# A change to a kernel

A Trainium2 kernel in Tile. Each change is traced through the code before it is run; then its result is given, and at the end why.

## The inputs

From the reference program:

~~~python
D_MODEL = 1024
BATCH = 1
SEQ = 512
DEPTH = 2
A_HEADS = 8
A_HEAD_DIM = 64
A_WIDTH = A_HEADS * A_HEAD_DIM
A_DECAY_LORA = 64
A_ICLR_LORA = 64
A_GATE_LORA = 128
A_GN_EPS = 64e-5
A_SIZES = (A_WIDTH, A_WIDTH, A_WIDTH, A_DECAY_LORA, A_ICLR_LORA, A_GATE_LORA)
A_COLS = sum(A_SIZES)
B_HEADS = 4
B_KEY_DIM = 64
B_VAL_DIM = 128
B_KEY_WIDTH = B_HEADS * B_KEY_DIM
B_VAL_WIDTH = B_HEADS * B_VAL_DIM
B_GATE_LORA = 16
B_GATE_TAU = 16.0
B_CHUNK = 64
B_NORM_EPS = 1e-5
B_SIZES = (B_KEY_WIDTH, B_KEY_WIDTH, B_VAL_WIDTH, B_VAL_WIDTH, B_GATE_LORA)
B_COLS = sum(B_SIZES)
EVEN_COLS = A_COLS + B_COLS
EVEN_OUT = A_WIDTH + B_VAL_WIDTH
C_HEADS = 8
C_HEAD_DIM = 128
C_WIDTH = C_HEADS * C_HEAD_DIM
C_IDX_HEADS = 4
C_IDX_DIM = 64
C_INDEX_TOPK = 256
C_QBLOCK = 128
C_SIZES = (C_WIDTH, C_HEAD_DIM, C_HEAD_DIM, C_IDX_HEADS * C_IDX_DIM, C_IDX_DIM, C_IDX_HEADS)
ODD_COLS = sum(C_SIZES)
ROPE_THETA = 10000.0
N_EXPERTS = 16
N_GROUPS = 4
TOP_K = 2
D_EXPERT = 256
LN_EPS = 1e-5
~~~

The reference program's inputs, by name, type and shape:

~~~text
x: float32 [1, 512, 1024]
w_in_even: float32 [1, 1024, 3344]
a_mu: float32 [1, 1792]
a_w0: float32 [1, 512]
a_w2: float32 [1, 64, 512]
a_a0: float32 [1, 512]
a_a2: float32 [1, 64, 512]
a_g2: float32 [1, 128, 512]
a_kk_scale: float32 [1, 512]
a_ka_scale: float32 [1, 512]
a_r_k: float32 [1, 8, 64]
a_gn_g: float32 [1, 512]
a_gn_b: float32 [1, 512]
b_gate_w2: float32 [1, 16, 256]
b_gate_b: float32 [1, 256]
b_norm_g: float32 [1, 512]
w_out_even: float32 [1, 1024, 1024]
w_in_odd: float32 [1, 1024, 1604]
c_ik_ln_g: float32 [1, 64]
c_ik_ln_b: float32 [1, 64]
w_out_odd: float32 [1, 1024, 1024]
ln1_g: float32 [2, 1024]
ln1_b: float32 [2, 1024]
ln2_g: float32 [2, 1024]
ln2_b: float32 [2, 1024]
router_w: float32 [1024, 16]
router_bias: float32 [16]
exp_w_gate: float32 [2, 16, 1024, 256]
exp_w_up: float32 [2, 16, 1024, 256]
exp_w_down: float32 [2, 16, 256, 1024]
~~~

## The kernel

This version passes the check below. Parts that the changes do not touch are left out, as marked.

~~~python
import math
from contextlib import ExitStack
import numpy as np
import concourse.bass as bass
import concourse.tile as tile
from concourse import mybir
from concourse._compat import with_exitstack
F32 = mybir.dt.float32
F32R = mybir.dt.float32r
I32 = mybir.dt.int32
BF16 = mybir.dt.bfloat16
AF = mybir.ActivationFunctionType
ALU = mybir.AluOpType
AX = mybir.AxisListType
PSUM = bass.MemoryType.PSUM
DRAM = bass.MemoryType.DRAM
P = 128
T = 512
# ... lines 19 to 29 stand in the diff
LN_EPS = 1e-5
PC_MU, PC_W0, PC_A0, PC_KK, PC_KA, PC_RK, PC_GNG, PC_GNB, PC_GB, PC_NG = 0, 14, 18, 22, 26, 30, 34, 38, 42, 44
NPRM = 48
# ... lines 33 to 38 left out
def split_hi_lo(nc, hi, lo, src):
    return (nc.scalar.copy(hi, src),
            nc.vector.tensor_tensor(lo, src, hi.bitcast(F32), op=ALU.subtract))
# ... lines 42 to 44 left out
    nc.tensor.matmul(out, al, bh, start=False, stop=stop)
def layer0_mixers(tc, k, I, dbg):
    nc = tc.nc
# ... lines 48 to 55 stand in the diff
        NV1, NV2, NSM, NSV, NCH = 13, 4, 3, 2, 1
        prm = cst.tile([P, NPRM], F32, name="prm")
        nc.sync.dma_start(prm, I["prm"])
# ... lines 59 to 62 left out
        xh = xp.tile([P, KC, T], F32R, name="xh", tag="xh")
        xl = xp.tile([P, KC, T], F32R, name="xl", tag="xl")
        first = k.w.get(I["w0"][0], cut=2)
        for c in range(KC):
            xr = vp.tile([P, T], F32, name="xr", tag="v", bufs=NV1)
            nc.sync.dma_start(xr, I["xT"][c * P:(c + 1) * P, :])
            split_hi_lo(nc, xh[:, c], xl[:, c], xr)
        def proj_cm(blk, ncol=P):
            wh, wl = (z[:, 0:KC * ncol].rearrange("p (k c) -> p k c", k=KC)
                      for z in (k.w.get(I["w0x"] if ncol < P else I["w0"][blk], KC * ncol) if blk else first))
            o = ps.tile([P, T], F32, name="pj", tag="pj", bufs=2)
            for c in range(KC):
                mm3(nc, o[:ncol], wh[:, c, :ncol], wl[:, c, :ncol], xh[:, c], xl[:, c], c == 0, c == KC - 1)
            return o
        def shifted(blk, dst):
            o = proj_cm(blk)
            tmp = pm.tile([P, T + 1], F32, name="shtmp", tag="shtmp")
            nc.gpsimd.memset(tmp[:, 0:1], 0.0)
            nc.scalar.activation(tmp[:, 1:T + 1], o, AF.Copy, scale=col(PC_MU, blk))
            nc.vector.scalar_tensor_tensor(dst, o, mcol(PC_MU, blk), tmp[:, 0:T], op0=ALU.mult, op1=ALU.add)
        xwa = pm.tile([P, T], F32, name="xwa", tag="xwa", bufs=1)
        shifted(0, xwa)
        xg = pm.tile([P, T], F32, name="xg", tag="xg", bufs=1)
        shifted(1, xg)
        if dbg:
            dbg("pm_xwa", xwa); dbg("pm_xg", xg)
# ... lines 89 to 96 left out
        rst = cload("c_rst", [P, T])
# ... lines 98 to 105 left out
        nc.scalar.activation(xg, xg, AF.Sigmoid)
        V = lambda name: vp.tile([P, T], F32, name=name, tag="v", bufs=NV1)
        V2 = lambda name: v2p.tile([P, T], F32, name=name, tag="v2", bufs=NV2)
        SM = lambda name, shape=(P, T): ps.tile(list(shape), F32, name=name, tag="sm", bufs=NSM)
        SV = lambda name, shape=(P, T): ps.tile(list(shape), F32, name=name, tag="sv", bufs=NSV)
        tt, stt, ts = nc.vector.tensor_tensor, nc.vector.scalar_tensor_tensor, nc.vector.tensor_scalar
# ... lines 112 to 118 left out
        def spread(small, n, V=V, SM=SM, eng=nc.gpsimd):
            w = V("sprd").rearrange("p (i e d) -> p i e d", i=NT, e=n)
            eng.tensor_copy(w, small.unsqueeze(3).to_broadcast([P, NT, n, P // n]))
            o = SM("sp")
            for i in range(NT):
# ... lines 124 to 129 stand in the diff
            nc.scalar.activation(sg, zp, AF.Sigmoid, bias=col(PC_W0, p))
            ap_ = SM("ap")
            mm(ap_, wa2[64:128, p * P:(p + 1) * P], xwa[64:128], start=True, stop=True)
# ... lines 133 to 148 left out
            pp = rp.tile([P, 8, 65], F32, name="pp", tag="pp")
# ... lines 150 to 156 left out
            ar = rp.tile([P, NT, 2, P], F32, name="ar", tag="ar")
# ... lines 158 to 184 left out
            AQ = rp.tile([P, 8, 256], F32, name="AQ", tag="AQ")
            R = rp.tile([P, NT, 2, P], F32, name="R", tag="R")
            TK = rp.tile([P, NT, 3, P], F32, name="TK", tag="TK")
# ... lines 188 to 242 left out
        def rwkv_solve(d):
            p, AQ, R, TK, xbd, ar, pp, yks, bon = (d[n] for n in ("p", "AQ", "R", "TK", "xbd", "ar", "pp", "yks", "bon"))
            U = sp.tile([P, NT, 2, P], F32, name="U", tag="U")
            for e in range(2):
# ... lines 247 to 259 left out
                z2 = SV("z2", (P, NT, P))
# ... lines 261 to 298 left out
            yp = SV("yp")
# ... lines 300 to 396 left out
        def gla_out():
# ... lines 398 to 404 left out
            for h in range(4):
# ... lines 406 to 413 left out
                if dbg:
                    dbg(f"yb{h}", k.y[:, 4 + h])
        st = [None] * 4
        for tok in L0_ORDER.split():
            if tok[0] == "p":
                st[int(tok[1])] = rwkv_pair(int(tok[1]))
            elif tok[0] == "s":
                rwkv_solve(st[int(tok[1])])
            elif tok[0] == "h":
                gla_heads(int(tok[1]))
            elif tok == "v":
                gla_v()
            elif tok == "c":
                k.constants(V)
            elif tok == "w":
                es2.close()
# ... lines 430 to 432 left out
def behind(tc, a, b, wait=False):
    c, r = mybir.DependencyClass, mybir.DependencyReason
    info = mybir.DependencyInfo(c.Sync, r.DATA) if wait else mybir.DependencyInfo(c.NoSync, r.DATA)
# ... lines 436 to 454 stand in the diff
            if self.flight and len(self.loads) >= self.flight:
                behind(self.tc, ld, self.loads[-self.flight], wait=True)
            self.loads.append(ld)
# ... lines 458 to 464 stand in the diff
    v = pool.tile(shape, F32, name=tag + "v", tag=tag + "v")
    nc.vector.tensor_scalar(v, src, scale, eps, op0=ALU.mult, op1=ALU.add)
# ... lines 467 to 479 left out
    for hf in range(2):
# ... lines 481 to 490 left out
def ln_root(nc, sm, mv, v, y, _=None):
# ... lines 492 to 496 left out
def out_proj_ln(tc, k, L, sm, hp, proj, g, b, order):
    nc = tc.nc
    gw, gs, bw = k.gw[L]
    stt = nc.vector.scalar_tensor_tensor
    B, R, HT, LG = {}, {}, {}, {}
# ... lines 502 to 506 left out
    def turn(i, hf):
        if hf == 0:
            HT[i] = hp.tile([P, KC, P], F32, name="hT", tag="hT")
        tp = k.ps.tile([P, 4, P], F32, name="htp", tag="sm", bufs=3)
        for c in range(4):
            cc = hf * 4 + c
            nc.tensor.transpose(tp[:, c], k.h[:, i, cc * P:(cc + 1) * P], k.ident)
        k.turned = nc.scalar.copy(HT[i][:, hf * 4:hf * 4 + 4], tp)
# ... lines 515 to 520 left out
        R[i] = ln_root(nc, sm, *m)
# ... lines 522 to 524 left out
        k.late = [nc.scalar.activation(t, k.eps, AF.Sigmoid)]
# ... lines 526 to 541 left out
    def rest():
# ... lines 543 to 555 left out
        def late():
# ... lines 557 to 559 left out
    before = None
    for i, hf in order:
# ... lines 562 to 587 left out
    for L in range(2):
# ... lines 589 to 597 left out
def route(nc, k, rp, sm, hp, lg, rest, dbg=None):
    tt, stt, ts = nc.vector.tensor_tensor, nc.vector.scalar_tensor_tensor, nc.vector.tensor_scalar
    R = lambda name, *sh, dt=F32: sm.tile([P] + list(sh), dt, name=name, bufs=1)
    K = lambda name, *sh, dt=F32: k.rp.tile([P] + list(sh), dt, name=name, tag=name)
# ... lines 602 to 607 left out
    pr = R("rpr", 16, 6)
# ... lines 609 to 611 left out
    gs = R("rgs", NT, 4)
    nc.vector.tensor_reduce(gs.rearrange("p i g -> p (i g)"), pr, axis=AX.X, op=ALU.max)
    gm, ing = R("rgm", NT, 1), R("ring", NT, 4)
    nc.vector.tensor_reduce(gm, gs, axis=AX.X, op=ALU.max)
    tt(ing, gs, gm.to_broadcast([P, NT, 4]), op=ALU.is_equal)
    tt(ing, ing, k.desc[:, None, 12:16].to_broadcast([P, NT, 4]), op=ALU.mult)
    nc.vector.tensor_reduce(gm, ing, axis=AX.X, op=ALU.max)
    tt(ing, ing, gm.to_broadcast([P, NT, 4]), op=ALU.not_equal)
    selm = R("rselm", NT, 16)
# ... lines 621 to 623 left out
    m8, r2, r1 = R("rm8", NT, 8), R("rr2", NT, 16), R("rr1", NT, 16)
# ... lines 625 to 629 left out
    M = R("rM", NT, 16, dt=BF16)
    ts(M, r2, BIG, None, op0=ALU.is_equal)
    cum = k.ps.tile([P, NT + 1, 16], F32, name="cum", tag="ch", bufs=1)
    for i in range(NT + 1):
        for j in range(min(i + 1, NT)):
            nc.tensor.matmul(cum[:, i], k.tri if j == i else k.ones, M[:, j], start=j == 0, stop=j == min(i, NT - 1))
# ... lines 636 to 639 left out
    OH = R("roh", 2, NT, 16)
    ts(OH[:, 0], r1, BIG, None, op0=ALU.is_equal)
    stt(OH[:, 1], r2, BIG, OH[:, 0], op0=ALU.is_equal, op1=ALU.subtract)
    L = K("rL", 2, NT, 3, 16, dt=F32R)
    tt(L[:, :, :, 0], OH, k.tok1.unsqueeze(3).to_broadcast([P, 2, NT, 16]), op=ALU.mult)
# ... lines 645 to 651 stand in the diff
    def lists(a, b):
        for n in range(8):
            nc.tensor.matmul(lst[:, a:b].rearrange("p a e -> p (a e)"), E[:, n // NT, n % NT],
                             L[:, n // NT, n % NT, a:b].rearrange("p a e -> p (a e)"), start=n == 0, stop=n == 7)
    lists(0, 1)
    tgt = K("rtgt", 16, dt=I32)
    ts(tgt, lst[:, 0], 1024.0, None, op0=ALU.add)
    gv, den, gf = R("rgv", 2, NT, 1), R("rden", NT, 1), R("rgf", 2, NT, 16)
    tt(tmp, s[:, None].to_broadcast([P, 2, NT, 16]), OH, op=ALU.mult)
    nc.vector.tensor_reduce(gv, tmp, axis=AX.X, op=ALU.add)
    tt(den, gv[:, 0], gv[:, 1], op=ALU.add)
    ts(den, den, ALPHA, None, op0=ALU.mult)
# ... lines 664 to 666 left out
    nc.scalar.copy(L[:, :, :, 1], gf)
    tt(L[:, :, :, 2], gf, L[:, :, :, 1].bitcast(F32), op=ALU.subtract)
    lists(1, 3)
    dl = K("rdl", NT, 2)
    for i in range(NT):
        ts(dl[:, i], lst[:, 0, 14:16], 1024.0 - P * i, None, op0=ALU.add)
    gate = K("rgate", 16)
    nc.scalar.copy(gate, lst[:, 1])
    tt(gate, gate, lst[:, 2], op=ALU.add)
    cnt = K("rcnt", 16)
    nc.vector.tensor_copy(cnt, cum[:, NT])
    mxc = R("rmxc", 1)
    nc.vector.tensor_reduce(mxc, cnt, axis=AX.X, op=ALU.max)
    ovf = K("rovf", 1, dt=I32)
    k.late.append(ts(ovf, mxc, 128.0, None, op0=ALU.is_gt))
    k.route = (rk, L, cnt, ovf, tgt, gate, dl)
    if dbg:
        dbg("r_gate", gate)
def overflow_lists(nc, k, rp):
    tt, stt, ts = nc.vector.tensor_tensor, nc.vector.scalar_tensor_tensor, nc.vector.tensor_scalar
    rk, Lr, cnt = k.route[:3]
    R = lambda name, *sh, dt=F32: rp.tile([P] + list(sh), dt, name=name)
    LB = R("oLB", 2, 3, 16)
    fl = R("ofl", 3, 16)
    for b in range(3):
        lst = k.ps.tile([P, 3, 16], F32, name="olst", tag="sm", bufs=3)
        n_ = 0
        for q in range(2):
            for i in range(NT):
                d = rp.tile([P, 1], F32, name="od", tag="od", bufs=2)
                ts(d, rk[:, q, i], -128.0 * (b + 1), None, op0=ALU.add)
                e_ = rp.tile([P, P], F32R, name="re", tag="re", bufs=2)
                ts(e_, k.iota, d, None, op0=ALU.is_equal)
# ... lines 700 to 704 left out
        ts(fl[:, b], cnt, 128.0 * (b + 1), None, op0=ALU.is_gt)
    f48 = fl.rearrange("p b e -> p (b e)")
    zero, inc, oh = R("ozero", 48), R("oinc", 48), R("ooh", 48)
    nc.vector.memset(zero, 0.0)
    nc.vector.tensor_tensor_scan(inc, f48, zero, 0.0, op0=ALU.add, op1=ALU.add)
    ecol = R("oecol", 3, 16)
    ts(ecol, k.desc[:, None, :].to_broadcast([P, 3, 16]), -1.0, 16.0, op0=ALU.mult, op1=ALU.add)
    tmp = R("otmp", 48)
    V = R("oV", 3, 7)
    srcs = [LB[:, 0].rearrange("p b e -> p (b e)"), LB[:, 1].rearrange("p b e -> p (b e)"), ecol.rearrange("p b e -> p (b e)")]
    for n in range(7):
        stt(oh, inc, float(n + 1), f48, op0=ALU.is_equal, op1=ALU.mult)
        for j, v in enumerate(srcs):
            tt(tmp, v, oh, op=ALU.mult)
            nc.vector.tensor_reduce(V[:, j, n:n + 1], tmp, axis=AX.X, op=ALU.add)
    tgt, ex = R("otgt", 7, dt=I32), R("oex", 7, dt=I32)
    ts(tgt, V[:, 0], 1024.0, None, op0=ALU.add)
    nc.vector.tensor_copy(ex, V[:, 2])
    return tgt, V[:, 1], ex
def overflow_block(nc, k, I, L, xp, hp, yp, xg, tgt, gate, ex, n):
    tt, stt = nc.vector.tensor_tensor, nc.vector.scalar_tensor_tensor
    e = nc.sync.value_load(ex[0:1, n:n + 1], min_val=0, max_val=15)
    nc.gpsimd.indirect_dma_start(out=xg, out_offset=None, in_=k.hD,
                                 in_offset=bass.IndirectOffsetOnAxis(ap=tgt[:, n:n + 1], axis=0),
                                 bounds_check=T - 1, oob_is_err=False)
    xT = xp.tile([P, KC, P], F32, name="oxT", tag="xgh")
    for hf in range(2):
        tp = k.ps.tile([P, 4, P], F32, name="oxtp", tag="sm", bufs=3)
        for c in range(4):
            cc = hf * 4 + c
            nc.tensor.transpose(tp[:, c], xg[:, cc * P:(cc + 1) * P], k.ident)
        nc.scalar.copy(xT[:, hf * 4:hf * 4 + 4], tp)
    gu = k.ps.tile([P, 512], F32, name="ogu", tag="pj", bufs=2)
    for j in range(4):
        w = xp.tile([P, 1024], F32, name="ow", tag="xgl")
        nc.sync.dma_start(w, I["wgu"][L, bass.ds(e, 1), :, j * 1024:(j + 1) * 1024].rearrange("o p c -> (o p) c"))
        for c2 in range(2):
            c = 2 * j + c2
            nc.tensor.matmul(gu, xT[:, c], w[:, c2 * 512:c2 * 512 + 512], start=c == 0, stop=c == KC - 1)
    sg = hp.tile([P, 256], F32, name="osg", tag="sg")
    nc.scalar.activation(sg, gu[:, 0:256], AF.Sigmoid)
    tt(sg, gu[:, 0:256], sg, op=ALU.mult)
    hh = hp.tile([P, 256], F32, name="ohh", tag="ohh", bufs=1)
    stt(hh, sg, gate[:, n:n + 1], gu[:, 256:512], op0=ALU.mult, op1=ALU.mult)
    tp = k.ps.tile([P, 2, P], F32, name="ohtp", tag="sm", bufs=3)
    for f in range(2):
        nc.tensor.transpose(tp[:, f], hh[:, f * P:(f + 1) * P], k.ident)
    ht = hp.tile([P, 2, P], F32, name="oht", tag="hth")
    nc.scalar.copy(ht, tp)
    wd = []
    for f in range(2):
        w = xp.tile([P, 1024], F32, name="ow", tag="xgl")
        nc.sync.dma_start(w, I["wdn"][L, bass.ds(e, 1), f].rearrange("o p c -> (o p) c"))
        wd.append(w)
    ys = yp.tile([P, D], F32, name="oys", tag="ys")
    for hf in range(2):
        cs = slice(hf * 512, hf * 512 + 512)
        yo = k.ps.tile([P, 512], F32, name="oyo", tag="sv", bufs=2)
        for f in range(2):
            nc.tensor.matmul(yo, ht[:, f], wd[f][:, cs], start=f == 0, stop=f == 1)
        nc.scalar.copy(ys[:, cs], yo)
    nc.gpsimd.indirect_dma_start(out=k.Y, out_offset=bass.IndirectOffsetOnAxis(ap=tgt[:, n:n + 1], axis=0),
                                 in_=ys, in_offset=None, bounds_check=T - 1, oob_is_err=False, compute_op=ALU.add)
def moe_ln(tc, k, I, L, w, xgp, xgs, tail, dbg):
    nc = tc.nc
    tt, stt = nc.vector.tensor_tensor, nc.vector.scalar_tensor_tensor
    with ExitStack() as es:
        pool = lambda name, bufs=1, **kw: es.enter_context(tc.tile_pool(name=f"{name}{L}", bufs=bufs, reuse_waits="tile", **kw))
        yp, rp, hp, xp = pool("my", 2), pool("mr"), pool("mh", 2), pool("mx", 2)
        tgt, gate, dl = k.route[4:]
        X, H = {}, {}
        def gather(e):
            xg = xgs[e % 3]
            nc.gpsimd.indirect_dma_start(out=xg, out_offset=None, in_=k.hD,
                                         in_offset=bass.IndirectOffsetOnAxis(ap=tgt[:, e:e + 1], axis=0),
                                         bounds_check=T - 1, oob_is_err=False)
            xh = xp.tile([P, KC, P], F32R, name="xgh", tag="xgh")
            xl = xp.tile([P, KC, P], F32R, name="xgl", tag="xgl")
            for hf in range(2):
                tp = k.ps.tile([P, 4, P], F32, name="xtp", tag="sm", bufs=3)
                for c in range(4):
                    cc = hf * 4 + c
# ... lines 787 to 799 stand in the diff
                    mm3(nc, gu, xh[:, c], xl[:, c], wh[:, cs], wl[:, cs], c == 0, c == KC - 1)
            sg = hp.tile([P, 256], F32, name="sg", tag="sg")
            nc.scalar.activation(sg, gu[:, 0:256], AF.Sigmoid)
            tt(sg, gu[:, 0:256], sg, op=ALU.mult)
            hh = hp.tile([P, 256], F32, name="hh", tag="hh")
            stt(hh, sg, gate[:, e:e + 1], gu[:, 256:512], op0=ALU.mult, op1=ALU.mult)
            H[e] = hh
        def hid_t(e):
            hh = H.pop(e)
# ... lines 809 to 811 left out
            hth = hp.tile([P, 2, P], F32R, name="hth", tag="hth")
            htl = hp.tile([P, 2, P], F32R, name="htl", tag="htl")
            split_hi_lo(nc, hth, htl, tp)
            H[e] = hth, htl
        def down(e):
# ... lines 817 to 823 stand in the diff
                cs = slice(hf * 512, hf * 512 + 512)
                yo = k.ps.tile([P, 512], F32, name="yo", tag="sv", bufs=2)
                for f in range(2):
                    mm3(nc, yo, hth[:, f], htl[:, f], wd[f][0][:, cs], wd[f][1][:, cs], f == 0, f == 1)
                if e >= 14:
                    split_hi_lo(nc, ys[0][:, cs], ys[1][:, cs], yo)
                else:
                    nc.scalar.copy(ys[:, cs], yo)
            if e >= 14:
                Y.append(ys)
                return
            nc.gpsimd.indirect_dma_start(out=k.Y, out_offset=bass.IndirectOffsetOnAxis(ap=tgt[:, e:e + 1], axis=0),
                                         in_=ys, in_offset=None, bounds_check=T - 1, oob_is_err=False, compute_op=ALU.add)
        Y = []
        def further():
            ov = nc.values_load(k.route[3][0:1, 0:1], min_val=0, max_val=1)
            with tc.If(ov > 0):
# ... lines 841 to 865 stand in the diff
        Z = [zp.tile([P, D], F32, name="z", tag="tl") for _ in range(NT)]
        for i in range(NT):
            ld = nc.sync.dma_start(Z[i], k.Y[i * P:(i + 1) * P, :])
        g, b = xgs[1], xgs[2]
        for v, n in ((g, "ln2g"), (b, "ln2b")):
            k.last_load = nc.sync.dma_start(v, I[n][L:L + 1, :].partition_broadcast(P))
            behind(tc, k.last_load, ld)
        S, X, ZP = {}, {}, {}
        def total(i):
            ZP[i] = [k.ps.tile([P, 512], F32, name="zt", tag=("pj", "sv")[i % 2], bufs=2) for _ in range(2)]
            for hf, zp_ in enumerate(ZP[i]):
                cs = slice(hf * 512, hf * 512 + 512)
                nc.tensor.matmul(zp_, k.ident, Z[i][:, cs], start=True, stop=False)
                for o, y in zip(onehot, Y):
# ... lines 880 to 891 left out
        def finish(i):
            X[i] = k.h[:, i] if L == 0 else Z[i]
            stt(X[i], Z[i], S[i][1], b, op0=ALU.mult, op1=ALU.add)
# ... lines 895 to 900 left out
        def gain(i):
            stt(Z[i], Z[i], -0.5, g, op0=ALU.mult, op1=ALU.mult)
            X[i] = k.h[:, i] if L == 0 else Z[i]
            nc.gpsimd.tensor_tensor(X[i], Z[i], b, op=ALU.add)
        for i in range(NT):
            total(i)
        step = {"s": stats, "c": centre, "r": root, "f": finish, "n": norm, "g": gain, "d": lambda i: done(i, X[i])}
        with tc.manual_schedule(engines={mybir.EngineType.DVE}):
            for tok in TAIL[L].split():
                step[tok[0]](int(tok[1]))
def bvec(nc, pool, src, name, n=D):
    t = pool.tile([P, n], F32, name=name)
    nc.sync.dma_start(t, src.partition_broadcast(P))
# ... lines 914 to 920 stand in the diff
        for hf in range(2):
            tp = k.ps.tile([P, 4, P], F32, name="x1tp", tag="sm", bufs=3)
# ... lines 923 to 929 stand in the diff
def dsa(tc, k, I, es, weights, xt, dbg):
    nc = tc.nc
    tt, stt, ts = nc.vector.tensor_tensor, nc.vector.scalar_tensor_tensor, nc.vector.tensor_scalar
    mm = nc.tensor.matmul
    ps = k.ps
    SM = lambda name, shape=(P, 512): ps.tile(list(shape), F32, name=name, tag="sm", bufs=3)
# ... lines 936 to 943 stand in the diff
    ikT = cst.tile([P, T], F32, name="ikT")
    iw = cst.tile([P, NT, 4], F32, name="iw")
    def chunks(name, grp, ncol, lo=None):
        n = 1024 // ncol
        n0 = len(w.loads)
        cw = [w.get(I[name][grp, :, j * n * ncol:min(KC, (j + 1) * n) * ncol], min(KC - j * n, n) * ncol, lo)
              for j in range((KC + n - 1) // n)]
# ... lines 951 to 957 stand in the diff
    ikg, ikb = bvec(nc, cst, I["ikg"], "ikg", 64), bvec(nc, cst, I["ikb"], "ikb", 64)
    def rope(dst, src, tab, nh, hd):
        h2 = hd // 2
        cosb = tab[:, 0:1].unsqueeze(1).to_broadcast([P, nh, 2, h2])
# ... lines 962 to 973 stand in the diff
        for c in range(KC):
            wh, wl = wch(c)
            mm3(nc, o[:, 0:ncol], xh[:, c], xl[:, c], wh, wl, c == 0, c == KC - 1)
        return o
    oik = cst.tile([P, NT, 68], F32, name="oik")
    def kvi(i, wch):
        tsl = slice(i * P, (i + 1) * P)
        o = proj(i, wch, 324)
        kr = wk.tile([P, 1, P], F32, name="kr", tag="kr")
        rope(kr, o[:, 0:128].unsqueeze(1), rq[:, i], 1, 128)
        nc.scalar.copy(vt[:, i], o[:, 128:256])
        nc.scalar.copy(oik[:, i], o[:, 256:324])
        tp = SM("tpk", (P, P))
        nc.tensor.transpose(tp, kr[:, 0], k.ident)
        nc.scalar.copy(kT[:, tsl], tp)
    def iq(i, wch):
        tsl = slice(i * P, (i + 1) * P)
        o = proj(i, wch, 256)
        iqr = wk.tile([P, 4, 64], F32, name="iqr", tag="iqr")
        rope(iqr, o[:, 0:256].rearrange("p (h d) -> p h d", h=4), ri[:, i], 4, 64)
        tp = SM("tpi", (P, 2, P))
        for q in range(2):
            nc.tensor.transpose(tp[:, q], iqr[:, 2 * q:2 * q + 2].rearrange("p h d -> p (h d)"), k.ident)
        nc.scalar.copy(iqT[:, :, tsl], tp)
    def ik():
        o = oik
        ts(iw, o[:, :, 64:68], 1.0 / 16.0, None, op0=ALU.mult)
# ... lines 1001 to 1008 left out
        z = wk.tile([P, NT, 64], F32, name="ikz", tag="iqr")
        tt(z, o[:, :, 0:64], bc(mv[:, :, 0:1]), op=ALU.subtract)
# ... lines 1011 to 1022 stand in the diff
            (nc.gpsimd if a_ else nc.vector).tensor_tensor(z2[:, :, a_].rearrange("p i (a d) -> p i a d", a=2), a, b, op=ALU.add)
        tp = SM("tpik", (P, NT, P))
        for i in range(NT):
            nc.tensor.transpose(tp[:, i], z2[:, i].rearrange("p a d -> p (a d)"), k.ident)
        nc.scalar.copy(ikT.rearrange("p (i t) -> p i t", i=NT), tp)
    qT, mb = {}, {}
    def q(i, hg, wch):
# ... lines 1030 to 1036 stand in the diff
            nc.tensor.transpose(tp[:, h], qr[:, h], k.ident)
        nc.scalar.copy(qT[i][:, hg * 4:hg * 4 + 4], tp)
    def select(i):
        N = (i + 1) * P
# ... lines 1041 to 1052 stand in the diff
            else:
                stt(acc[:, 0:N], rl[:, 0:N], iw[:, i, h:h + 1], acc[:, 0:N], op0=ALU.mult, op1=ALU.add)
        tt(acc[:, i * P:N], acc[:, i * P:N], cm, op=ALU.add)
        for r in range(16):
            m8 = sm.tile([P, 8], F32, name="m8", tag="m8")
            nc.vector.max(m8, acc[:, 0:N])
            nc.vector.match_replace(acc[:, 0:N], m8, acc[:, 0:N], -3e38)
# ... lines 1060 to 1066 stand in the diff
        ol = xt.tile([P, D], F32R, name="tl", tag="tl").rearrange("p (c t) -> p c t", c=KC)
        for hg in range(2):
            PT = [at.tile([P, 4, P], F32, name="PT", tag="PT", bufs=4) for _ in range(i + 1)]
            Lm = []
            for h in range(4):
                lm = at.tile([P, T], F32, name="Lm", tag="Lm", bufs=4)
# ... lines 1073 to 1077 left out
                ts(mx, mx, -sc, None, op0=ALU.mult)
# ... lines 1079 to 1081 left out
                Lm.append(lm)
            for j in range(i + 1):
                tp = SM("ptp", (P, 4, P))
                for h in range(4):
                    nc.tensor.transpose(tp[:, h], Lm[h][:, j * P:(j + 1) * P], k.ident)
                nc.scalar.copy(PT[j], tp)
            op_ = ps.tile([P, 4, P], F32, name="ao", tag="ch", bufs=1)
# ... lines 1089 to 1096 stand in the diff
        iq(i, wb)
# ... lines 1098 to 1105 stand in the diff
                q(i, hg, wq[hg])
        elif tok[0] == "s":
            select(i)
# ... lines 1109 to 1112 left out
    if dbg:
        for i in range(NT):
            dbg(f"att{i}", O[i][0].bitcast(F32))
    return w, hp, lambda c, i: (O[i][0][:, c], O[i][1][:, c])
@with_exitstack
def tile_trunk(ctx, tc, I, out, dbg=None):
    nc = tc.nc
    k = Ctx()
    k.I = I
    k.ps = ctx.enter_context(tc.tile_pool(name="ps", bufs=1, space=PSUM))
    cp = ctx.enter_context(tc.tile_pool(name="cp", bufs=1))
    dp = ctx.enter_context(tc.tile_pool(name="dp0", bufs=1, space=DRAM))
    k.ident = load_const(nc, cp, I, "c_ident", [P, P])
    hy = cp.tile([P, KC * T], F32, name="hy")
    k.rp = ctx.enter_context(tc.tile_pool(name="rp", bufs=1))
    k.y = hy.rearrange("p (c t) -> p c t", c=KC)
    k.h = hy.rearrange("p (i d) -> p i d", i=NT)
    trunk(tc, ctx, k, I, out, dp, dbg)
def trunk(tc, ctx, k, I, out, dp, dbg):
    nc = tc.nc
    with ExitStack() as es:
        def pool(name, bufs=1, to=es, **kw):
            return to.enter_context(tc.tile_pool(name=name, bufs=bufs, reuse_waits="tile", **kw))
        rc = rp = k.rp
        def constants(V):
# ... lines 1138 to 1141 left out
            k.iota = load_const(nc, k.rp, I, "c_iota", [P, P])
# ... lines 1143 to 1161 left out
        def gather_bufs(xgp):
            xgs = [xgp.tile([P, D], F32, name=f"xg{j}", tag=f"xg{j}") for j in range(3)]
            return xgs
        def load_wo(L, w, js, lo=None):
# ... lines 1166 to 1173 left out
        def mixer_out(L, proj, to, hp, order, vec):
            sm = pool(f"sm{L}", 2, to)
            g, b = vec
            for v, n in ((g, "ln1g"), (b, "ln1b")):
                nc.sync.dma_start(v, I[n][L:L + 1, :].partition_broadcast(P))
            with tc.manual_schedule(engines={mybir.EngineType.DVE, mybir.EngineType.Pool}):
                rest = out_proj_ln(tc, k, L, sm, hp, proj, g, b, order)
                route(nc, k, rp, sm, hp, k.lg, rest, dbg)
            if dbg:
                dbg(f"h{L}", k.h); dbg(f"lg{L}", k.lg)
        with ExitStack() as ex:
            with ExitStack() as e1:
                e2 = e1.enter_context(ExitStack())
                k.xp, k.pm = (e2.enter_context(tc.tile_pool(name=n, bufs=b)) for n, b in (("l0x", 1), ("l0pm", 2)))
                o = Ctx()
                def out_first():
                    few = pool("wraw", FEW, e1, side="right")
                    spl = pool("wspl0", NSPL, e1, side="right")
                    o.w = w = Weights(tc, [(few, FEW)], spl, FLIGHT)
                    o.few = few
                    o.yh = k.xp.tile([P, KC, T], F32R, name="yh", tag="xh")
                    o.yl = k.xp.tile([P, KC, T], F32R, name="yl", tag="xl")
                    o.yt = lambda c, i: tuple(z[:, c, i * P:(i + 1) * P] for z in (o.yh, o.yl))
                    for c in YORDER[:-1]:
                        split_hi_lo(nc, o.yh[:, c], o.yl[:, c], k.y[:, c])
                    o.wo = load_wo(0, w, (2, 3, 0, 1))
                    for i in PART:
                        nc.vector.scalar_tensor_tensor(half(i, 0), resid(i, 0), ALPHA, products(o.wo, o.yt, i, 0, YORDER[:-1]),
                                                       op0=ALU.mult, op1=ALU.add)
                def resid(i, hf):
                    x = k.pm.tile([P, T + 1], F32, name="xr", tag="shtmp")[:, 0:T]
                    nc.sync.dma_start(x, I["x"][i * P:(i + 1) * P, hf * 512:hf * 512 + 512])
                    return x
                def proj(i, hf):
                    if hf or i not in PART:
                        nc.vector.scalar_tensor_tensor(half(i, hf), resid(i, hf), ALPHA, products(o.wo, o.yt, i, hf, YORDER),
                                                       op0=ALU.mult, op1=ALU.add)
                    else:
                        nc.vector.tensor_tensor(half(i, hf), half(i, hf), products(o.wo, o.yt, i, hf, YORDER[-1:]), op=ALU.add)
                k.out_first = out_first
# ... lines 1214 to 1248 stand in the diff
    out = np.zeros((len(blocks), P, KC, P), w.dtype)
    for b, idx in enumerate(blocks):
        out[b] = w[:, idx].reshape(KC, P, P).transpose(1, 0, 2)
    return out.reshape(len(blocks), P, KC * P)
def host_layout(inp):
    A = {n: np.asarray(v) for n, v in inp.items()}
    I = {}
    x = A["x"][0]
    I["x"] = x
    I["xT"] = np.ascontiguousarray(x.T)
    r = lambda a, n: list(range(a, a + n))
# ... lines 1260 to 1263 left out
    mu_blocks = list(blocks)
# ... lines 1265 to 1274 left out
    for base, n, cnt in ((PC_W0, "a_w0", 4), (PC_A0, "a_a0", 4), (PC_KK, "a_kk_scale", 4), (PC_KA, "a_ka_scale", 4),
                         (PC_RK, "a_r_k", 4), (PC_GNG, "a_gn_g", 4), (PC_GNB, "a_gn_b", 4), (PC_GB, "b_gate_b", 2),
                         (PC_NG, "b_norm_g", 4)):
        prm[:, base:base + cnt] = A[n][0].reshape(cnt, P).T
# ... lines 1279 to 1286 left out
    I["wgu"] = np.ascontiguousarray(wg).reshape(2, 16, P, KC * 512)
# ... lines 1288 to 1292 left out
        I[n] = np.ascontiguousarray(z).reshape(g, P, KC * len(cols) // g)
# ... lines 1294 to 1316 left out
    same = (s // 64) == (t // 64)
# ... lines 1318 to 1336 left out
    arrays, I = {}, {}
# ... lines 1338 to 1340 left out
        I[name] = nc.dram_tensor(f"in_{name}_dram", a.shape, mybir.dt.from_np(a.dtype), kind="ExternalInput").ap()
# ... lines 1342 to 1346 left out
~~~

## The check

Each version is built for the chip and then run in the instruction-level simulator with its race detector on. The run must end, and the outputs must be finite and agree with the reference within bounds. A version can fail by a data race, a semaphore race, a deadlock, NaN or inf, wrong values, a read of memory that it has not written, or a refusal by the build. The simulator fills memory that was never written with NaN and refuses most reads of bytes that still belong to an earlier tile. Tile gives a tile its slot at its first write; tiles of one tag take their slots in the order in which the code first writes them, while other ready work may be reordered; a deadlock over slots is found when the kernel is built. The race detector takes semaphore waits and drains, with what follows from them, as order. Queue order serves between TensorE's matmuls and transposes, except in the row-tile case below; on another engine it does not order a compute instruction's write after an earlier compute instruction's read, whatever the distance. It also counts as data races, when nothing orders them, two engines on one PSUM bank and 32-partition quadrant, reads included; two matmuls from different row tiles of one tiling mode into one bank and quadrant; and two Pool instructions in which different Q7 cores both read or both write the same 16 partitions, the cores being counted from each operand's start partition. A wait on an engine's compute instruction covers its earlier compute instructions. Most reads of SBUF or PSUM bytes last written under another tensor's name are refused, padding included.

## Change 1, to the kernel above

~~~diff
--- before.py
+++ after.py
@@ -19,11 +19,17 @@
 D = 1024
 NT = T // P
 KC = D // P
-FEW = 3
+FEW = 8
 L0_ORDER = "p0 p1 c s0 v p2 h0 s1 p3 h1 s2 o s3 w"
 YORDER = [4, 5, 6, 7, 0, 1, 2, 3]
 PART = (2, 3, 0, 1)
-NRAW, NSPL, FLIGHT = (14, 4, 11, 10), 6, 3
+NRAW, NSPL, FLIGHT = (11, 4, 11, 2, 3), 5, 3
+HSLOT = ((2, 3, 0, 1), (0, 3, 2, 1))
+FUR = 1
+NPRE, LO0 = (0, 2), (0, 1, 2, 3)
+DORDER, ORD1 = "q0 s3 a0 q3 s2 q2 a3 s1 q1 a2 a1", (0, 3, 2, 1)
+ROPE, LO1 = 512, "pvvp"
+XB, PAD = 0, 2
 TAIL = ["s0 c0 r0 f0 s1 n1 d0 s2 n2 g1 s3 g2 d1 c3 r3 f3 d2 d3", "s0 c0 r0 f0 d0 s1 n1 s2 n2 g1 s3 g2 c3 r3 f3 d1 d2 d3"]
 CDEC = math.exp(-0.5)
 ALPHA = 4.0 ** 0.25
@@ -48,8 +54,10 @@
     with ExitStack() as es:
         pool = lambda name, bufs=1, to=es, **kw: to.enter_context(tc.tile_pool(name=name, bufs=bufs, **kw))
         xp, pm, cst, sml = k.xp, k.pm, pool("l0c"), pool("l0sm")
-        v2p, sp, rp, dr = pool("l0v2"), pool("l0s"), pool("l0r", 2), pool("l0d", 2, space=DRAM)
+        v2p, sp, dr = pool("l0v2"), pool("l0s"), pool("l0d", 2, space=DRAM)
+        rp1 = pool("l0r1")
         es2 = es.enter_context(ExitStack())
+        rps = pool("l0r0", 1, es2), rp1
         k.w = Weights(tc, [(pool("l0wr", 2, es2), 2)], pool("l0ws", 2, es2))
         vp, ln, kq = pool("l0v", 1, es2), pool("l0ln", 1, es2), pool("l0kq", 2, es2)
         ps = k.ps
@@ -124,6 +132,7 @@
                 nc.tensor.transpose(o[:, i * P:(i + 1) * P], w[:, i].rearrange("p e d -> p (e d)"), ident)
             return o
         def rwkv_pair(p):
+            rp = rps[p % 2]
             zp = SM("zp")
             mm(zp, wa2[0:64, p * P:(p + 1) * P], xwa[0:64], start=True, stop=True)
             sg = V("sg")
@@ -436,19 +445,23 @@
     tc.add_manual_dep(a.ins, b.ins.name, info, reason="order of transfers")
 class Weights:
     def __init__(self, tc, raws, split, flight=None):
-        self.tc, self.nc, self.split, self.flight = tc, tc.nc, split, flight
+        self.tc, self.nc, self.flight = tc, tc.nc, flight
+        self.splits = split if isinstance(split, list) else [split]
         self.loads = []
         self.rings(raws)
     def rings(self, raws):
-        self.turn, self.n = [p for p, n in raws for _ in range(n)], 0
+        self.turn, self.n = [r for raw in raws for r in ([raw[0]] * raw[1] if isinstance(raw, tuple) else [raw])], 0
+    def pair(self):
+        self.splits.append(self.splits.pop(0))
+        return [self.splits[-1].tile([P, 1024], F32R, name=n, tag=n) for n in ("wh", "wl")]
     def slot(self):
         self.n += 1
-        return self.turn[(self.n - 1) % len(self.turn)]
+        s = self.turn[(self.n - 1) % len(self.turn)]
+        return s if isinstance(s, bass.AP) else s.tile([P, 1024], F32, name="wr", tag="wr")
     def get(self, src, n=1024, lo=None, cut=1, late=()):
         nc = self.nc
-        r = self.slot().tile([P, 1024], F32, name="wr", tag="wr")
-        h = self.split.tile([P, 1024], F32R, name="wh", tag="wh")
-        l = self.split.tile([P, 1024], F32R, name="wl", tag="wl")
+        r = self.slot()
+        h, l = self.pair()
         for j in range(cut):
             s = slice(j * n // cut, (j + 1) * n // cut)
             ld = nc.sync.dma_start(r[:, s], src[:, s])
@@ -458,7 +471,7 @@
             with ExitStack() as es:
                 for ins in late:
                     es.enter_context(self.tc.issue_after(ins.ins))
-                nc.scalar.copy(h[:, s], r[:, s])
+                self.hi = nc.scalar.copy(h[:, s], r[:, s])
                 (lo or nc.vector).tensor_tensor(l[:, s], r[:, s], h[:, s].bitcast(F32), op=ALU.subtract)
         return h, l
 def rsqrt_col(nc, pool, src, scale, eps, shape, tag):
@@ -645,7 +658,7 @@
     tmp, rk = R("rtmp", 2, NT, 16), K("rk", 2, NT, 1)
     tt(tmp, cum[:, None, 0:NT].to_broadcast([P, 2, NT, 16]), OH, op=ALU.mult)
     nc.vector.tensor_reduce(rk, tmp, axis=AX.X, op=ALU.add)
-    E = hp.tile([P, 2, NT, P], F32R, name="rE", tag="hT")
+    E = k.E or hp.tile([P, 2, NT, P], F32R, name="rE", tag="hT")
     for q in range(2):
         tt(E[:, q], k.iota[:, None, :].to_broadcast([P, NT, P]), rk[:, q].to_broadcast([P, NT, P]), op=ALU.is_equal)
     lst = k.ps.tile([P, 3, 16], F32, name="lst", tag="sm", bufs=3)
@@ -787,13 +800,15 @@
                     nc.tensor.transpose(tp[:, c], xg[:, cc * P:(cc + 1) * P], k.ident)
                 split_hi_lo(nc, xh[:, hf * 4:hf * 4 + 4], xl[:, hf * 4:hf * 4 + 4], tp)
             X[e] = xh, xl
-        def gate_up(e, mid=None):
+        W = {}
+        def chunk(e, j):
+            return w.get(I["wgu"][L, e, :, j * 1024:(j + 1) * 1024], lo=nc.gpsimd if (j in LO0 if e == 0 else j == (1 if e > 13 else 3)) else None,
+                         late=k.late if e < 2 and (e or j > 1) else ())
+        def gate_up(e):
             xh, xl = X.pop(e)
             gu = k.ps.tile([P, 512], F32, name="gu", tag="pj", bufs=2)
             for j in range(4):
-                if j == 2 and mid:
-                    mid()
-                wh, wl = w.get(I["wgu"][L, e, :, j * 1024:(j + 1) * 1024], lo=nc.gpsimd if j == 3 or e == 0 else None, late=k.late if e < 2 and (e or j > 1) else ())
+                wh, wl = W.pop((e, j), None) or chunk(e, j)
                 for c2 in range(2):
                     c = 2 * j + c2
                     cs = slice(c2 * 512, c2 * 512 + 512)
@@ -817,7 +832,7 @@
             hth, htl = H.pop(e)
             wd = [w.get(I["wdn"][L, e, f], late=k.late if e < 2 else ()) for f in range(2)]
             if e >= 14:
-                ys = tuple(w.split.tile([P, D], F32R, name=n, tag=n) for n in ("wh", "wl"))
+                ys = w.pair()
             else:
                 ys = yp.tile([P, D], F32, name="ys", tag="ys")
             for hf in range(2):
@@ -841,25 +856,28 @@
                 tgt2, gate2, ex = overflow_lists(nc, k, rp)
                 for n in range(7):
                     overflow_block(nc, k, I, L, xp, hp, yp, xgs[0], tgt2, gate2, ex, n)
+        for j in range(NPRE[L]):
+            W[0, j] = chunk(0, j)
+        if FUR == -2:
+            further()
         gather(0)
         gather(1)
-        onehot = [xgp.tile([P, NT, P], F32R, name=f"onehot{j}") for j in range(2)]
+        if FUR == -1:
+            further()
+        E = k.E or xgp.tile([P, 2, NT, P], F32R, name="onehot")
+        onehot = [E[:, j] for j in range(2)]
         for j, o in enumerate(onehot):
             tt(o, k.iota[:, None, :].to_broadcast([P, NT, P]), dl[:, :, j:j + 1].to_broadcast([P, NT, P]), op=ALU.is_equal)
         gate_up(0)
         for e in range(16):
-            if e == 15:
+            if e == FUR:
                 further()
             hid_t(e)
             if e + 2 < 16:
                 gather(e + 2)
-            if e + 1 < 15:
+            if e + 1 < 16:
                 gate_up(e + 1)
-                down(e)
-            elif e == 14:
-                gate_up(15, lambda: down(14))
-            else:
-                down(15)
+            down(e)
     zp, done = tail()
     with ExitStack() as es:
         sm = es.enter_context(tc.tile_pool(name=f"msm{L}", bufs=2, reuse_waits="tile"))
@@ -914,7 +932,7 @@
     return t
 def x1_split(nc, k, open_pool):
     xt = k.x1p = open_pool()
-    k.x1 = []
+    k.x1, k.split = [], {}
     def done(i, x):
         h = xt.tile([P, D], F32R, name="th", tag="th").rearrange("p (c t) -> p c t", c=KC)
         l = xt.tile([P, D], F32R, name="tl", tag="tl").rearrange("p (c t) -> p c t", c=KC)
@@ -923,7 +941,7 @@
             for c in range(4):
                 cc = hf * 4 + c
                 nc.tensor.transpose(tp[:, c], x[:, cc * P:(cc + 1) * P], k.ident)
-            last = split_hi_lo(nc, h[:, hf * 4:hf * 4 + 4], l[:, hf * 4:hf * 4 + 4], tp)
+            k.split[i, hf] = last = split_hi_lo(nc, h[:, hf * 4:hf * 4 + 4], l[:, hf * 4:hf * 4 + 4], tp)
         k.x1.append((h, l))
         k.after = last
     return xt, done
@@ -936,8 +954,14 @@
     SV = lambda name, shape=(P, 512): ps.tile(list(shape), F32, name=name, tag="sv", bufs=2)
     pool = lambda name, bufs=1, **kw: es.enter_context(tc.tile_pool(name=name, bufs=bufs, side="right", reuse_waits="tile", **kw))
     at, sm, wk, cst = pool("da", 2), pool("ds", 2), pool("dw", 2), pool("dc")
+    pool("pad").tile([P, PAD * 256], F32, name="pad")
     w = weights()
     hp = pool("dh")
+    turns = [0] * 4
+    def part(j):
+        turns[j] += 1
+        return k.room[j][:, turns[j] % 2 * 512:turns[j] % 2 * 512 + 512]
+    LOS = [nc.gpsimd if c == "p" else None for c in LO1]
     kT = cst.tile([P, T], F32, name="kT")
     vt = cst.tile([P, NT, P], F32, name="vt")
     iqT = hp.tile([P, 2, T], F32, name="iqT", tag="hT")
@@ -951,7 +975,8 @@
         behind(tc, w.loads[n0], k.last_load)
         k.last_load = w.loads[-1]
         return lambda c: tuple(z[:, (c % n) * ncol:(c % n + 1) * ncol] for z in cw[c // n])
-    wa = chunks("w1a", 0, 324)
+    wa = chunks("w1a", 0, 324, LOS[0])
+    if XB: behind(tc, k.split[XB, 0][0], w.hi)
     rq = load_const(nc, cst, I, "c_ropeq", [P, NT, 2, 64])
     ri = load_const(nc, cst, I, "c_ropei", [P, NT, 2, 32])
     cm = load_const(nc, cst, I, "c_caus", [P, P])
@@ -962,12 +987,12 @@
         sinb = tab[:, 1:2].to_broadcast([P, nh, h2])
         s4 = src.rearrange("p h (a d) -> p h a d", a=2)
         v = lambda z: z[:, 0:nh * hd].rearrange("p (h a d) -> p h a d", h=nh, a=2)
-        a = v(wk.tile([P, 512], F32, name="rpa", tag="rpa"))
+        a = v(part(0))
         tt(a, s4, cosb, op=ALU.mult)
-        b = v(wk.tile([P, 512], F32, name="rpb", tag="rpb", bufs=1))
+        b = v(k.room[3][:, 0:512])
         stt(b[:, :, 0], s4[:, :, 1], -1.0, sinb, op0=ALU.mult, op1=ALU.mult)
         tt(b[:, :, 1], s4[:, :, 0], sinb, op=ALU.mult)
-        nc.gpsimd.tensor_tensor(dst.rearrange("p h (a d) -> p h a d", a=2), a, b, op=ALU.add)
+        (nc.gpsimd if nh * hd > ROPE else nc.vector).tensor_tensor(dst.rearrange("p h (a d) -> p h a d", a=2), a, b, op=ALU.add)
     def proj(i, wch, ncol):
         o = ps.tile([P, 512], F32, name="pq", tag="pj", bufs=2)
         xh, xl = k.x1[i]
@@ -1011,12 +1036,12 @@
         tt(z, z, bc(rs), op=ALU.mult)
         tt(z, z, ikg[:, None, :].to_broadcast([P, NT, 64]), op=ALU.mult)
         tt(z, z, ikb[:, None, :].to_broadcast([P, NT, 64]), op=ALU.add)
-        z2 = wk.tile([P, NT, 2, 64], F32, name="ikz2", tag="qr")
+        z2 = part(1).rearrange("p (i a d) -> p i a d", i=NT, a=2)
         v = lambda y: y[:, 0:NT * 64].rearrange("p (i a d) -> p i a d", i=NT, a=2)
-        a = v(wk.tile([P, 512], F32, name="rpa", tag="rpa"))
+        a = v(part(0))
         z4 = z.rearrange("p i (a d) -> p i a d", a=2)
         tt(a, z4, ri[:, :, 0:1].to_broadcast([P, NT, 2, 32]), op=ALU.mult)
-        b = v(wk.tile([P, 512], F32, name="rpb", tag="rpb", bufs=1))
+        b = v(k.room[3][:, 0:512])
         stt(b[:, :, 0], z4[:, :, 1], -1.0, ri[:, :, 1], op0=ALU.mult, op1=ALU.mult)
         tt(b[:, :, 1], z4[:, :, 0], ri[:, :, 1], op=ALU.mult)
         for a_ in range(2):
@@ -1030,7 +1055,7 @@
         if hg == 0:
             qT[i] = at.tile([P, 8, P], F32, name="qT", tag="qT")
         o = proj(i, wch, 512)
-        qr = wk.tile([P, 4, P], F32, name="qr", tag="qr")
+        qr = part(1).rearrange("p (h d) -> p h d", h=4)
         rope(qr, o.rearrange("p (h d) -> p h d", h=4), rq[:, i], 4, 128)
         tp = SM("tpq", (P, 4, P))
         for h in range(4):
@@ -1041,12 +1066,12 @@
         if i == 0:
             mb[0] = cm
             return
-        acc = wk.tile([P, T], F32, name="acc", tag="acc", bufs=1)
+        acc = k.room[3][:, 512:1024]
         for h in range(4):
             hs = slice(64 * (h % 2), 64 * (h % 2) + 64)
             sp = SV("isc")
             mm(sp[:, 0:N], iqT[hs, h // 2, i * P:(i + 1) * P], ikT[hs, 0:N], start=True, stop=True)
-            rl = wk.tile([P, T], F32, name="rl", tag="rl")
+            rl = part(2)
             nc.scalar.activation(rl[:, 0:N], sp[:, 0:N], AF.Relu)
             if h == 0:
                 ts(acc[:, 0:N], rl[:, 0:N], iw[:, i, h:h + 1], None, op0=ALU.mult)
@@ -1060,7 +1085,7 @@
         mb[i] = at.tile([P, T], F32, name="mb", tag="mb")
         ts(mb[i][:, 0:N], acc[:, 0:N], -3e38, -1e30, op0=ALU.not_equal, op1=ALU.mult)
     sc = 128.0 ** -0.5
-    O = []
+    O = {}
     def attend(i):
         N = (i + 1) * P
         oh = xt.tile([P, D], F32R, name="th", tag="th").rearrange("p (c t) -> p c t", c=KC)
@@ -1089,8 +1114,8 @@
             for j in range(i + 1):
                 mm(op_.rearrange("p h t -> p (h t)"), vt[:, j], PT[j].rearrange("p h t -> p (h t)"), start=j == 0, stop=j == i)
             split_hi_lo(nc, oh[:, hg * 4:hg * 4 + 4], ol[:, hg * 4:hg * 4 + 4], op_)
-        O.append((oh, ol))
-    wb = chunks("w1b", 0, 256, nc.gpsimd)
+        O[i] = oh, ol
+    wb = chunks("w1b", 0, 256, LOS[1])
     for i in range(NT):
         kvi(i, wa)
     for i in range(NT):
@@ -1098,8 +1123,8 @@
         if i == 0:
             ik()
     with tc.issue_after(k.after[0].ins), tc.issue_after(k.after[1].ins):
-        wq = [chunks("w1q", 0, 512), chunks("w1q", 1, 512, nc.gpsimd)]
-    for tok in "q0 s1 q1 a0 s2 q2 a1 s3 q3 a2 a3".split():
+        wq = [chunks("w1q", 0, 512, LOS[2]), chunks("w1q", 1, 512, LOS[3])]
+    for tok in DORDER.split():
         i = int(tok[1])
         if tok[0] == "q":
             for hg in range(2):
@@ -1214,35 +1239,43 @@
                 layer0_mixers(tc, k, I, dbg)
                 w, few, c = o.w, o.few, YORDER[-1]
                 split_hi_lo(nc, o.yh[:, c], o.yl[:, c], k.y[:, c])
-                raws = [(pool("wraw0", NRAW[0], e1, side="right"), NRAW[0]), (few, FEW)]
+                raws = [(few, FEW), (pool("wraw0", NRAW[0], e1, side="right"), NRAW[0])]
                 w.rings(raws)
                 xgp = pool("xg0_", 1, e1, side="right")
                 xgs = gather_bufs(xgp)
+                k.E = xgp.tile([P, 2, NT, P], F32R, name="rE")
                 nc.gpsimd.memset(xgs[0], 0.0)
                 mixer_out(0, proj, e2, pool("hTp", 1, e2), [(i, hf) for i in (2, 3, 0, 1) for hf in range(2)], xgs[1:])
                 e2.close()
-                w.rings(raws + [(pool("wraw0b", NRAW[1], e1, side="right"), NRAW[1])])
-                moe_ln(tc, k, I, 0, w, xgp, xgs,
-                       lambda: x1_split(nc, k, lambda: pool("x1t", NT, ex)), dbg)
+                elow = e1.enter_context(ExitStack())
+                low = pool("wrawb", NRAW[1], elow)
+                w.rings(raws + [(low, NRAW[1])] + [k.h[:, i] for i in HSLOT[0]])
+                moe_ln(tc, k, I, 0, w, xgp, xgs, lambda: elow.close() or x1_split(nc, k, lambda: pool("x1t", NT, ex)), dbg)
             if dbg:
                 dbg("x1", k.h)
+            few = pool("wraw1", 3, side="right")
+            room = pool("room", side="right")
+            k.room = [room.tile([P, D], F32, name=f"room{j}") for j in range(4)]
             with ExitStack() as e1:
-                w, hp, yt = dsa(tc, k, I, e1, lambda: Weights(tc, [(pool("wraw1", 3, e1, side="right"), 3)], pool("wspl1", 8, e1, side="right")),
-                                k.x1p, dbg)
+                w, hp, yt = dsa(tc, k, I, e1, lambda: Weights(tc, [(few, 3)], [p for n in (5, 3) for p in [pool(f"wspl{n}", n, e1, side="right")] * n]), k.x1p, dbg)
                 lnp = pool("lnp1", 1, e1)
+                k.E = None
                 wo = load_wo(1, w, range(NT), nc.gpsimd)
                 def proj(i, hf):
                     nc.vector.scalar_tensor_tensor(half(i, hf), half(i, hf), ALPHA, products(wo, yt, i, hf, range(KC)),
                                                    op0=ALU.mult, op1=ALU.add)
-                mixer_out(1, proj, e1, hp, [(i, hf) for i in range(NT) for hf in range(2)],
+                mixer_out(1, proj, e1, hp, [(i, hf) for i in ORD1 for hf in range(2)],
                           [lnp.tile([P, D], F32, name=n) for n in ("ln1g", "ln1b")])
         with ExitStack() as e1:
+            right = lambda name, n: (pool(name, n, e1, side="right"), n)
+            raws = [(few, 3)] + k.room + [right("wraw2", NRAW[2])]
             xgp = pool("xg1_", 1, e1, side="right")
             xgs = gather_bufs(xgp)
             for xg in xgs:
                 nc.gpsimd.memset(xg, 0.0)
-            w = Weights(tc, [(pool(f"wraw2{n}", NRAW[n], e1, side="right"), NRAW[n]) for n in (2, 3)],
-                        pool("wspl2", NSPL, e1, side="right"), FLIGHT)
+            spl = right("wspl2", NSPL)[0]
+            raws += [k.h[:, i] for i in HSLOT[1]] + [right("wraw3", NRAW[3]), right("wraw4", NRAW[4])]
+            w = Weights(tc, raws, spl, FLIGHT)
             moe_ln(tc, k, I, 1, w, xgp, xgs, lambda: (
                 pool("zt", NT, e1), lambda i, x: nc.sync.dma_start(out[i * P:(i + 1) * P, :], x)), dbg)
 def _blocks(w, blocks):
~~~

### Trace

**Step 1. Hunks in order.**
- Constants: FEW 3→8, NSPL 6→5, NRAW changed, and new HSLOT, FUR, NPRE, LO0, DORDER, ORD1, ROPE, LO1, XB and PAD.
- layer0_mixers: the `l0r` pool (2 bufs) becomes `l0r0` inside es2 and `l0r1` outside it; `rp = rps[p % 2]`.
- Weights: a ring may now hold APs, and split tiles come from `pair()`.
- route: `E = k.E or hp.tile(...)`.
- moe_ln: chunk prefetch, one `onehot` tile (or `k.E`), `further()` moved from e == 15 to e == FUR, and gate_up/down reordered.
- x1_split: `k.split` dict.
- dsa: pad pool; `wk` tiles rpa, rpb, qr, rl and acc become slices of `k.room`; rope's add goes to VectorE; O becomes a dict; DORDER.
- trunk: pools `wrawb` (left), `room`, `wraw1`, `wraw2`, `wraw3`, `wraw4`; `k.h` rows serve as raw slots.

**Step 2. l0r split.** Pairs 0 and 2 use `l0r0`, pairs 1 and 3 use `l0r1`, one buffer per tag. The order is "p0 p1 c s0 v p2 h0 s1 p3": p2's tiles follow s0 and p3's follow s1, so each slot's last reader is earlier in code. `rp1` opens before es2, so es2 closes above it. This holds.

**Step 3. Weight rings.** A tuple expands to n pool entries; an AP stays single. `slot()` returns an AP as is. `k.h[:, i]` is [P, 1024] F32, the shape of a "wr" tile. Is h still needed while MoE loads overwrite it? The tail takes Z from `k.Y`, gathers use `k.hD`, and `X[i] = k.h[:, i]` is a destination. Earlier readers (transposes, stores) are on the same tensor `hy`, so Tile's access history orders the loads behind them. `load_wo`'s body is left out, so its need of split slots is not counted here.

**Step 4. Split pairs for the last experts.** After gate_up(15) the pairs go wd14a, wd14b, ys14, wd15a, wd15b, ys15. With five slots, ys14, wd15a, wd15b and ys15 can all be held at once, so both can stay to `total`. In dsa the list holds one pool five times and another three times, a rotation of eight.

**Step 5. k.E.** In layer 0 the matmuls of `lists` read E, then the `onehot` writes overwrite both halves. It is one tensor and both halves are fully written before `total` reads them. In layer 1 `k.E = None` precedes mixer_out, so both fallbacks apply. Closed.

**Step 6. dsa order.** The string is "q0 s3 a0 q3 s2 q2 a3 s1 q1 a2 a1". qT has two slots: q2 takes its slot after a0, q1 after a3. mb has two: mb[1] follows a3. Does a3's `oh` collide with x1[1], still needed by q1? x1[3] and x1[2] have had their last reads by q3 and q2, so two "th" slots are releasable before a3. Even if x1[1]'s slot were required, q1's projection does not depend on a3's split and may be scheduled ahead. There is no cycle here.

**Step 7. room slices.** `part(j)` alternates 0:512 and 512:1024 with j in 0..2. room[3] holds b in its lower half and acc in its upper half. rl and acc are written over 0:N before 0:N is read; b is written in both halves before the add. Each is read under the name it was written under.

**Step 8. further() at e == 1.** The pool is `pool("mx", 2)`, so tags "xgh" and "xgl" have two slots each. By hand:
- gather(0) and gather(1) write X[0] and X[1], filling both slots.
- gate_up(0) pops and reads X[0].
- e = 0: gather(2) writes X[2] into the slot X[0] left; gate_up(1) reads X[1]; down(0).
- e = 1: `if e == FUR: further()` runs before hid_t(1), gather(3) and gate_up(2).

At that point X[2] is live, its xl holding one "xgl" slot until the matmuls of gate_up(2), written after the If.

**Step 9. What the If body needs.** `overflow_block` writes `xT` under "xgh" and each `w` under "xgl". In the j loop one `ow` at a time is enough, so one free slot serves, as it does for `xT`. Then `for f in range(2): w = xp.tile(..., tag="xgl")` makes wd[0] and wd[1]. The matmuls are written hf0/f0, hf0/f1, hf1/f0, hf1/f1 with `wd[f][:, cs]`. wd[0] cannot be released before hf1/f0, which lies behind hf0/f1 in code, and that needs wd[1]. If TensorE keeps that order, both must be live together: two slots, plus X[2].xl, makes three in a tag of two.

**Step 10. Can anything free the third slot?** The only release of X[2].xl is gate_up(2), outside and after the If. The block is scheduled as one unit that outside instructions cannot enter. Could gate_up(2) be placed wholly before the unit? It is later in code, and the If waits only for `ovf`, ready since route; no printed line pulls it ahead. Under the former e == 15, gate_up(15) had been emitted in trip 14, so no X was live: that protection came from the old position and is lost. Whether overflow happens at run time does not matter, since slots are assigned at build.

**Step 11. Other users of the block.** xgs[0] is free: X[0]'s transposes precede, and gather(3) follows. "ys", "sg" and "hth" have their earlier readers in code before the If. Only "xgl" is short.

**Step 12. Weighing.** The ring and order changes close on printed lines; the layer-0 space total cannot be formed. The "xgl" shortage comes in layer 0's MoE and does not depend on data. wd[1] likely waits for X[2].xl, whose reader waits for the If to finish. The forecast is a slot deadlock found at build; the remaining doubt is whether the scheduler can hoist gate_up(2) ahead of the If.

Verdict before the run: it deadlocks (chance of passing: 27 in 100).

### Result

The version deadlocked.

~~~text
DeadlockException: Deadlock detected!
Tile wh_4708 (needed by I-4711, InstTensorCopy from kernel.py::474) is waiting for a slot of tag 'wh' (without tag= or offset=, a tile's tag is its name) of pool 'wspl0' (bufs=5); all of that tag's slots are held by wh_4649, wh_4661, wh_4673, wh_4685, wh_4702.
Tile oxT_4157 (needed by I-3948, BassTileConditionalBlock from kernel.py::855) is waiting for a slot of tag 'xgh' of pool 'mx0' (bufs=2); only 1 of that tag's slots is held (by xgh_3832), but this control-flow block can't start until as many are free as its body uses.
Tile wr_5228 (needed by I-5231, InstDMACopy from kernel.py::467) is waiting for a slot of tag 'wr' (without tag= or offset=, a tile's tag is its name) of pool 'wraw0' (bufs=11); all of that tag's slots are held by wr_4707, wr_4760, wr_4772, wr_4784, wr_5104, wr_5116, wr_5128, wr_5145, wr_5151, wr_5204, wr_5216.
If the tiles on a line above must be live at the same time, raise bufs= for their tag or give some of them another tag.
  line 1376, in kernel: with tile.TileContext(nc) as tc:
~~~

## Trying a fix

Steps 8 to 10 found it: the If (oxT_4157, I-3948) finds xgh_3832, likely X[2], holding one of two mx0 slots until gate_up(2), written after it. The wspl0 and wraw0 lines likely queue behind it. FUR = -2 keeps it early, before any gather.

~~~diff
--- before.py
+++ after.py
@@ -26,5 +26,5 @@
 NRAW, NSPL, FLIGHT = (11, 4, 11, 2, 3), 5, 3
 HSLOT = ((2, 3, 0, 1), (0, 3, 2, 1))
-FUR = 1
+FUR = -2
 NPRE, LO0 = (0, 2), (0, 1, 2, 3)
 DORDER, ORD1 = "q0 s3 a0 q3 s2 q2 a3 s1 q1 a2 a1", (0, 3, 2, 1)
~~~

Before gather(0) no xgh or xgl tile exists, and first writes of a tag keep code order, so the gathers' first writes of xgh and xgl cannot overtake the block. Its PSUM tags have only earlier readers, and the chunks prefetched in layer 1 sit in a pool the body never uses. The new risk is that the block now opens the fresh mr, mh and mx pools over reused space. The layer-1 rings, hidden until now, weigh more. Chance of passing: 68 in 100.

The patched version passed the check.

The pass confirms the move: at `FUR = -2` no X tile is live, so the patch cures the fault for the check; it was not run on a chip. The forecast's "now opens the fresh mr" is false: among printed lines only `further()` passes that pool's `rp` on, so the block opened it at `FUR = 1` too. The `If` now stands in code before both first gathers and gate_up(0), where the change had it after them. `FUR = 15` is another place where no X tile is live; it was not tried with the rest of the change.

## Why change 1 failed

By Tile's rule, tiles of one tag are first written in code order. gate_up(2) writes `gu` under "pj", and `overflow_block` writes `ogu` under "pj" earlier in code, so the reader of X[2] cannot go ahead of the block that waits for X[2]'s slot. The earlier position, `if e == 15`, came after gate_up(15) had popped the last X, which protected the kernel.

On a chip. The build stops while the instructions are being ordered, so no program exists and nothing reaches a chip.

The trace in hindsight. The forecast was right, with the wrong tag named. Step 8 decided it: X[2] is live across the `If`.

Step 9, "one free slot serves, as it does for `xT`": false; the message shows one of two "xgh" slots held and the block still blocked, so the body, with seven blocks, evidently counts both. Step 11, "Only "xgl" is short": false; "xgh" is the tag reported. The "xgl" shortage that steps 9 and 12 rest on is likely real, but not named.

Step 10, "the If waits only for `ovf`": false; it also waits for slots. The doubt left in step 12, hoisting gate_up(2), is closed by `ogu` and `gu` sharing "pj". The patched version changes only `FUR`, so the room, ring and dsa lines passed with it as they stand, together and not each alone.

To carry over. When a `tc.If` is moved within a pipelined loop, list the tiles live at the new place in every tag its body uses, and see whether their last reader stands after the block. Count the slots of the whole body, not of one pass through it.
